# A change to a kernel

A Trainium2 kernel in raw Bass. Each change is traced through the code before it is run; then its result is given, and at the end why.

## The inputs

From the reference program:

~~~python
D_MODEL = 1024
BATCH = 1
SEQ = 256
DEPTH = 1
N_MEM = 256
D_MIX = D_MODEL
DN_HEADS = 4
DN_HEAD_DIM = 128
DN_WIDTH = DN_HEADS * DN_HEAD_DIM
CONV_WIDTH = 4
CHUNK = 64
S5_WIDTH = D_MIX - DN_WIDTH
S5_CH_PER_GROUP = 16
S5_GROUPS = S5_WIDTH // S5_CH_PER_GROUP
S5_STATE = 64
X_HEADS = 4
X_HEAD_DIM = D_MODEL // X_HEADS
D_FF = -(-8 * D_MODEL // (3 * 256)) * 256
EPS = 1e-6
OFF_Q = 0
OFF_K = OFF_Q + DN_WIDTH
OFF_V = OFF_K + DN_WIDTH
OFF_Z = OFF_V + DN_WIDTH
OFF_A = OFF_Z + DN_WIDTH
OFF_B = OFF_A + DN_HEADS
OFF_U = OFF_B + DN_HEADS
D_IN = OFF_U + S5_WIDTH
DEPTH_2 = 2
HEAD_DIM = 64
N_HEADS = D_MODEL // HEAD_DIM
N_SB_HEADS = N_HEADS // 2
N_MOBA_HEADS = N_HEADS - N_SB_HEADS
N_FOX_HEADS = N_HEADS
Q_BLOCK = 128
MOBA_BLOCK = 256
MOBA_TOPK = 3
ROPE_THETA = 10000.0
MEM_LEN = 256
XA_HEADS = 4
XA_HEAD_DIM = 64
XA_DIM = XA_HEADS * XA_HEAD_DIM
D_FF_2 = 2816
CONV_WIDTH_2 = 3
RMS_EPS = 1e-6
NEG_INF = -1e9
N_EVEN = (DEPTH_2 + 1) // 2
N_ODD = DEPTH_2 // 2
def setup_inputs(seed=0):
    out = dict(first_inputs(seed))
    for name, value in second_inputs(seed + 1).items():
        if name != "x":
            out[name + "_2"] = value
    return out
def setup_inputs(seed=0):
    import zlib
    import numpy as np
    out = dict(_drawn_inputs(seed))
    spreads = {}
    factors = {'norm_mix_g': 3.097,
     'dn_norm_g': 4.849,
     's5_a_re': 8.0,
     's5_a_im': 3.014,
     's5_b_re': 4.348,
     's5_b_im': 4.272,
     's5_c_re': 4.276,
     's5_c_im': 4.274,
     's5_log_dt': 3.15,
     's5_b_glu': 8.0,
     'norm_x_g': 8.0,
     'norm_mem_g': 8.0,
     'norm_ffn_g': 3.123,
     'norm_mix_g_2': 3.486,
     'norm_xa_g_2': 8.0,
     'norm_mem_g_2': 8.0,
     'norm_ffn_g_2': 2.951,
     'ffn_conv_b_2': 2.914,
     'final_norm_g_2': 2.791}
    for name, (base, spread) in spreads.items():
        noise = np.random.default_rng([zlib.crc32(name.encode()), seed]).standard_normal(out[name].shape)
        drawn = base * np.exp(spread * noise) if base else spread * noise
        out[name] = __import__('jax').numpy.asarray(drawn.astype(out[name].dtype))
    for name, factor in factors.items():
        out[name] = (out[name] * factor).astype(out[name].dtype)
    return out
~~~

## The kernel

This version passes the check below. Parts that the changes do not touch are left out, as marked.

~~~python
import itertools
from contextlib import ExitStack
import numpy as np
import concourse.bass as bass
from concourse import mybir
P = 128
T = 256
D = 1024
KD = D // P
TT = T // P
F32, F32R, BF16, I32 = mybir.dt.float32, mybir.dt.float32r, mybir.dt.bfloat16, mybir.dt.int32
ACT = mybir.ActivationFunctionType
# ... lines 13 to 15 left out
NF = 22
# ... lines 17 to 147 left out
    half = 32
# ... lines 149 to 155 left out
class Signals:
# ... lines 157 to 159 left out
    def sem(self, label):
        if label not in self.sems:
            self.sems[label] = self.ctx.enter_context(self.nc.semaphore(label))
            self.counts[label] = 0
        return self.sems[label]
    def inc(self, label, *events, by=1):
        sem = self.sem(label)
        self.counts[label] += by
        for e in events:
            assert e not in self.events, e
            self.events[e] = (label, self.counts[label])
        return sem, by
    def at(self, event):
        if self.known is None:
            return self.sem("first_pass"), 1
        label, value = self.known[event]
        return self.sem(label), value
# ... lines 177 to 202 left out
def build(nc, io, known):
    with ExitStack() as ctx:
        sig = Signals(nc, ctx, known)
        inc, at, last = sig.inc, sig.at, sig.last
# ... lines 207 to 218 left out
        H = sb("h", [P, KD, T])
        K1, V1 = sb("k1", [P, KD, T]), sb("v1", [P, TT, D])
        KM, VM = sb("k_mem2", [P, 2, 2, T]), sb("v_mem2", [P, 2, TT, T])
# ... lines 222 to 224 left out
        R, MR1, MR2 = (sb(n, [P, T])[:] for n in ("rstd", "mem_rstd1", "mem_rstd2"))
        RC = sb("rstd_cols", [P, 3, TT])
        SQ = sb("squares", [P, 2, T])
        SMALL = sb("small", [P, 512])
# ... lines 229 to 232 left out
        PS = ctx.enter_context(nc.psum_tensor("banks", [P, 8, 512], F32))
        bank = [PS[:, i, :] for i in range(8)]
# ... lines 235 to 241 left out
                v = v.rearrange("p (a b c) -> p a b c", a=shape[0], b=shape[1])
            return v
        def par(name, i=0, rows=slice(0, P), n=1):
            return PARS[rows, PAR[name] + i:PAR[name] + i + n]
        def con(name, w=None, at_=0, rows=slice(0, P)):
            c = CON[name] + at_
# ... lines 248 to 253 stand in the diff
        def sel(h, lo, n, w=P):
            return CONS[lo:lo + n, CON["ident"] + lo + h:CON["ident"] + lo + h + 1].to_broadcast([n, w])
        def acc(key):
            return bank[ACC_BANK[key]]
        def pair_banks(p):
# ... lines 259 to 263 left out
        def act_ring(name, f):
            return (A, 7 - (NF - 1 - f) % 3) if name == "ffn0" else (B, f % 3)
# ... lines 266 to 308 left out
        QF, KF, VF = area(0, KD, T), area(2048, KD, T), area(4096, TT, D)
        SQM = area(0, KD, T)
# ... lines 311 to 333 left out
        def _(sp):
            sp.dma_start(PARS[:], io["pars"]).then_inc(*inc("pars_landed", "pars", by=16))
            sp.dma_start(H[:], io["x"]).then_inc(*inc("x_landed", "x", by=16))
            for s in range(SLOTS):
# ... lines 338 to 350 left out
                if s == FIRST["ffn0"] + 8:
                    sp.wait_ge(*at(("h", "f0", 0)))
                    sp.dma_start(LATE, io["late"]).then_inc(*inc("late_landed", "late", by=16))
                    sp.dma_start(POSI, io["pos"].to_broadcast([P, T])).then_inc(*inc("pos_landed", "pos", by=16))
# ... lines 355 to 358 left out
            for c in range(4):
                m = slice(2 * c, 2 * c + 2)
                sp.wait_ge(*at(("out", c)))
                sp.dma_start(io["out"][:, m, :], H[:, m, :]).then_inc(*inc("out_stored", ("stored", c), by=16))
            sp.wait_ge(*at(("stored", 3)))
        @block.tensor
        def _(pe):
            mm, tp = nc.tensor.matmul, nc.tensor.transpose
# ... lines 367 to 376 left out
            def three(out, w, x, start, stop, weights_move=False, check=False):
                for n, (wi, xi) in enumerate(((0, 0), (0, 1), (1, 0))):
                    l, r = (x[xi], w[wi]) if weights_move else (w[wi], x[xi])
                    ins = mm(out, l, r, start=start and n == 0, stop=stop and n == 2, skip_group_check=check)
                return ins
            def blocks(s, b, n=1):
                c = slice(b * P, (b + n) * P)
                return WHI[:, ring(s), c], WLO[:, ring(s), c]
            def pair(x, k, cols=slice(0, T)):
                return x[0][:, k, cols], x[1][:, k, cols]
            def raw(s, b, n=1):
                return RAW[:, s % RAW_SLOTS, b * P:(b + n) * P]
            def fm(name, m, x, x_ready, whole_sum=None, sums=None, ahead_of=()):
                K = SHAPE[name][0]
                out = acc_take((name, m))[:, 0:T]
                for n, k in enumerate(MIX_TURN if name == "w_out" else range(K)):
# ... lines 393 to 407 left out
                    if ev:
                        ins.then_inc(*inc("product_done", *ev))
                if m == 0 and whole_sum:
                    whole_mean_square(whole_sum)
            def tok_slot(name, j, x, x_ready, sums=None, middle=None):
# ... lines 413 to 416 left out
                for b in range(8 * j // w, 8 * (j + 1) // w):
# ... lines 418 to 425 left out
                    for tt in range(TT):
# ... lines 427 to 430 left out
                        else:
                            ins = three(out, blocks(s, b * w % 8, w), pair(x, k, cols), k == 0, k == K - 1,
                                        weights_move=True)
                        ev = ([("slot", s)] if b * w % 8 + w == 8 and tt == TT - 1 else [])
                        ev += [(name, nh, tt)] if k == K - 1 else []
                        if ev:
                            ins.then_inc(*inc("product_done", *ev))
                    if nh == 0 and sums:
                        sums(k)
            def mean_square(tag, m, out=None, of=None, by=None):
                pe.wait_ge(*at(("sq", of or tag, m)))
                squares = SQM[:, m, :] if (of or tag) in OWN_SQUARES else SQ[:, sq_slot(tag, m), :]
                ins = mm(bank[2][:, 0:T] if out is None else out, ONES_D[:] if by is None else by, squares,
                         start=m == 0, stop=m == KD - 1)
                ins.then_inc(*inc("sums_done", ("sum", tag, m)))
# ... lines 446 to 643 left out
            def sum_x():
                pe.wait_ge(*at(("ssq", "x", KD - 1)))
                mm(bank[2][:, 0:T], ONES_D[:], SQM[:, 0, :], start=True, stop=True).then_inc(
# ... lines 647 to 725 left out
            def x_turn(h):
                pe.wait_ge(*at(("p", "xa", h)))
                for tt in range(TT):
                    for kt in range(TT):
                        ins = tp(bank[2 + h][:, kt * T + tt * P:kt * T + tt * P + P],
                                 XPROB[:, h % 2, tt, kt * P:(kt + 1) * P], ident)
                ins.then_inc(*inc("turned_done", ("tp", "xa", h)))
            def x_values(h):
# ... lines 734 to 738 left out
                for dt in range(2):
                    for kt in range(TT):
                        c = h * 256 + dt * P
                        ins = mm(o[:, dt * T:(dt + 1) * T], V1[:, kt, c:c + P], XPROBT[:, h % 2, kt, :],
                                 start=kt == 0, stop=kt == TT - 1)
# ... lines 744 to 749 left out
                    x_turn(X_TURN_AT[u])
                if u in X_VALUES_AT:
                    x_values(X_VALUES_AT[u])
            late = lambda k: ("whole", "mem2l", k)
            fm("m_k1", 0, MEM2L, late, ahead_of={2: lambda: x_scores(3), 6: lambda: x_turn(2)})
# ... lines 755 to 760 stand in the diff
                    if f < NF:
                        for g in range(2):
                            out = acc_take((name, 2 * f + g))[:, 0:T]
                            slot_ready(s)
                            for k in range(KD):
# ... lines 766 to 769 left out
                                if name == "ffn0":
                                    w = blocks(s, k)
                                    mm(acc((name, 2 * f + g)), w[0], B_PARTS[:, k, :, :].rearrange("p a b -> p (a b)"),
                                       start=k == 0, stop=False)
                                    ins = mm(out, w[1], BH[:, k, :], start=False, stop=k == KD - 1)
                                else:
# ... lines 776 to 795 stand in the diff
                    for m in range(4 * half, 4 * half + 4):
                        for tt in range(TT):
                            ins = tp(bank[4 + m // 2][:, m % 2 * T + tt * P:m % 2 * T + (tt + 1) * P],
                                     VF[:, tt, m * P:(m + 1) * P], ident)
                        if m % 2:
                            ins.then_inc(*inc("turned_done", (name, "bank", m // 2)))
            ffn("ffn0", "f0")
            def sums_mx0(k):
                pe.wait_ge(*at(("final_weights", 7)))
                mean_square("mx0", k, by=FIN_BOTH[k])
            def pair_turn(tag, p):
                pe.wait_ge(*at(("p", tag, p)))
                for i in range(3):
                    for e, b in enumerate(pair_banks(p)):
                        ins = tp(bank[b][:, i * P:(i + 1) * P], PROB[p % 2][:, e, i * P:(i + 1) * P], ident)
                ins.then_inc(*inc("turned_done", ("tp", tag, p)))
            def pair_values(block_, p, ready, probs):
                pe.wait_ge(*at(ready))
                if p >= 4:
                    for tt in range(TT):
# ... lines 816 to 853 left out
            def sb_cum(p):
# ... lines 855 to 862 left out
                ins.then_inc(*inc("turned_done", ("sb_cum", p)))
# ... lines 864 to 918 left out
            def memory_values_half(j):
# ... lines 920 to 923 left out
                for k in range(4 * j, 4 * j + 4):
                    pe.wait_ge(*at(late(k)))
                    for tt in range(TT):
# ... lines 927 to 930 left out
                        if ev:
                            ins.then_inc(*inc("product_done", *ev))
            def memory_attention(l):
# ... lines 934 to 943 left out
                for h in range(4):
# ... lines 945 to 951 left out
                    ins.then_inc(*inc("turned_done", ("tp", tag, h)))
# ... lines 953 to 969 left out
            def fox_scores(p):
# ... lines 971 to 978 left out
                for e, b in enumerate(pair_banks(p)):
                    pick = FOX_SEL[0:96, 2 * p + e:2 * p + e + 1]
                    for tt in range(TT):
                        out = bank[b][:, tt * P:tt * P + (tt + 1) * P]
                        mm(out, CB[0:96, 0, tt * P:(tt + 1) * P], pick.to_broadcast([96, (tt + 1) * P]),
                           start=False, stop=False, skip_group_check=True)
                        mm(out, pick.to_broadcast([96, P]), CB[0:96, 1, 0:(tt + 1) * P],
# ... lines 986 to 991 left out
            mm(bank[2][:, 0:T], ONES_D[:], SQM[:, 0, :], start=True, stop=True).then_inc(
                *inc("sums_done", ("sum", "mx1", KD - 1)))
            fm("fox_f", 0, A, lambda k: ("a_lo", "mx1", k))
            for u in range(20):
# ... lines 996 to 1000 left out
                if u == 1:
                    rstd_cols("mx1", R)
# ... lines 1003 to 1007 left out
                    p = FOX_VALUES_AT[u]
                    pair_values("fox", p, ("pt", "fox", p), turned[p])
            residual("fox_o", B, lambda k: ("att_in", "fox", k), ahead_of={4: lambda: last_values("fox", "fox")})
            for m in range(2):
                fm("m_q1", m, A, lambda k: ("a_lo", "xa1", k), whole_sum="xa1")
# ... lines 1013 to 1020 stand in the diff
            done = [0]
            def ahead(s):
                while done[0] < ready_by(s):
                    n = SPLIT[done[0]]
                    act.wait_ge(*at(("w_raw", n)))
                    if done[0] >= SPLIT_SLOTS:
                        act.wait_ge(*at(("slot", SPLIT[done[0] - SPLIT_SLOTS])))
                    do(WHI[:, ring(n), :], RAW[:, n % RAW_SLOTS, :], ACT.Copy).then_inc(
                        *inc("w_hi_made", ("w_hi", n)))
                    done[0] += 1
            def ln_exp():
                act.preload_act_table_set("natural_log_exp_and_others")
            def silu_set():
                act.preload_act_table_set("silu_and_others")
            def square(tag, m, src, ready, scale=1.0):
# ... lines 1036 to 1038 left out
                dst = SQM[:, m, :] if tag in OWN_SQUARES else SS if m == 0 and tag in SUMMED else \
                    MEM_SQ[:, sq_slot(tag, m), :] if m == 0 and tag in POOL_SUMMED else SQ[:, sq_slot(tag, m), :]
                do(dst, src, ACT.Square, scale=scale).then_inc(*inc("squares", ("sq", tag, m)))
            def hi(tag, m, x, src, ready, after=None, key="a_hi"):
# ... lines 1043 to 1045 left out
                do(x[0][:, m, :], src, ACT.Copy).then_inc(*inc("input_hi", (key, tag, m)))
            def hi_gained(tag, m, x, src, g, ready):
                act.wait_ge(*at(ready))
                do(x[0][:, m, :], src, ACT.Copy, scale=par(g, m)).then_inc(*inc("input_hi", ("a_hi", tag, m)))
            def rstd(tag, dst, src=None, label=None):
# ... lines 1051 to 1053 left out
                do(dst, bank[2][:, 0:T] if src is None else src, ACT.Ln, bias=eps).then_inc(*inc("rstd", ("r_ln", label)))
                act.wait_ge(*at(("r_ln", label)))
                do(dst, dst, ACT.Exp, scale=-0.5).then_inc(*inc("rstd", ("r", label)))
            def step(ins):
                ins.then_inc(*inc("scalar_step"))
                act.wait_ge(*last("scalar_step"))
            def s5_trig():
                act.wait_ge(*at("s5_turns"))
                do(SMALL[:, 96:112], SMALL[:, 80:96], ACT.Abs).then_inc(*inc("s5_act", "s5_abs"))
# ... lines 1063 to 1065 left out
                do(SMALL[:, 128:144], SMALL[:, 96:112], ACT.Sin, scale=-SIN_2PI, bias=par("half_pi")).then_inc(
# ... lines 1067 to 1069 left out
            do(SMALL[:, 0:16], par("log_dt", n=16), ACT.Exp).then_inc(*inc("s5_act", "s5_dt"))
            do(SMALL[0:4, 504:505], par("a_log", rows=slice(0, 4)), ACT.Exp).then_inc(*inc("s5_act", "exp_a_log"))
# ... lines 1072 to 1080 left out
            do(NCRE, CRE, ACT.Copy, scale=-1.0).then_inc(*inc("s5_act", "s5_ncre"))
            act.wait_ge(*at("c_im"))
            do(CIM, CIM, ACT.Copy, scale=-1.0).then_inc(*inc("s5_act", "s5_cneg"))
# ... lines 1084 to 1089 left out
            def s5_lag0():
                act.wait_ge(*at("s5_lag0_ps"))
                do(LAG0, bank[5][:, 0:P].rearrange("p (a b) -> p a b", a=4), ACT.Copy).then_inc(*inc("s5_act", "s5_lag0"))
            def s5_ncare():
                act.wait_ge(*at("s5_care"))
                do(NCARE, CARE, ACT.Copy, scale=-1.0).then_inc(*inc("s5_act", "s5_ncare"))
            def s5_tables(n):
# ... lines 1097 to 1100 left out
                do(ei_, TR, ACT.Sin, scale=SIN_2PI).then_inc(*inc("s5_act", ("s5_ei", n)))
                do(er_, TR, ACT.Abs).then_inc(*inc("s5_act", ("s5_eabs", n)))
                act.wait_ge(*at(("s5_eabs", n)))
                do(er_, er_, ACT.Sin, scale=-SIN_2PI, bias=half_pi_c).then_inc(*inc("s5_act", ("s5_e", n)))
            def conv_first(c):
                act.wait_ge(*at(("xs", c)))
                do(QKV[:, c, :], XS[:, c % 2, :], ACT.Copy, scale=par("conv_w", 36 + c)).then_inc(
# ... lines 1108 to 1111 left out
            def tok_out(name, nh, dst, i, tts=range(TT)):
                w = min(SHAPE[name][1], 4) * P
                for tt in tts:
                    act.wait_ge(*at((name, nh, tt)))
                    do(dst[:, tt, nh * w:(nh + 1) * w], acc((name, nh, tt))[:, 0:w], ACT.Copy,
                       scale=RC[:, i, tt:tt + 1]).then_inc(
                        *inc("tok_out", (name, "out", nh, tt), ("acc", (name, nh, tt))))
            turn = delta_banks(bank)
            def delta_l2_squares(i):
# ... lines 1121 to 1124 left out
                do(XS, QKV[:, 2 * i:2 * i + 2, :], ACT.Square).then_inc(*inc("delta_act", ("qk_sq", i)))
            def delta_l2_norm(i):
# ... lines 1127 to 1129 left out
                do(RN, turn[("l2", i)][0].rearrange("p (a b) -> p a b", a=2), ACT.Ln, bias=eps_c, scale=-1.0).then_inc(
                    *inc("delta_act", ("free", ("l2", i))))
                act.wait_ge(*last("delta_act"))
                do(RN, RN, ACT.Exp, scale=-0.5).then_inc(*inc("delta_act", ("rn", i)))
            def delta_gate_rows():
                act.wait_ge(*at("ab"))
                do(MEM_SQ[0:4, 0, :], GATE[0:4, 0, :], ACT.Abs, bias=par("dt_bias", rows=slice(0, 4))).then_inc(
                    *inc("delta_act"))
                act.wait_ge(*last("delta_act"))
                do(MEM_SQ[0:4, 0, :], MEM_SQ[0:4, 0, :], ACT.Exp, scale=-1.0).then_inc(*inc("delta_act"))
                act.wait_ge(*last("delta_act"))
                do(MEM_SQ[0:4, 0, :], MEM_SQ[0:4, 0, :], ACT.Ln, bias=one_c[0:4, :]).then_inc(
                    *inc("delta_act", "softplus_ln"))
            def delta_exps():
                for half in range(2):
                    act.wait_ge(*at(("dt_arg", half)))
                    do(DT[:, 4 * half:4 * half + 4, :], DT[:, 4 * half:4 * half + 4, :], ACT.Exp).then_inc(
                        *inc("delta_act", ("dt_exp", half)))
                    b = turn[("gb", half)][0].rearrange("p (a b) -> p a b", a=2)
                    do(E1[:, 2 * half:2 * half + 2, :], b[:, :, P:T], ACT.Exp).then_inc(
                        *inc("delta_act", ("free", ("gb", half))))
                act.wait_ge(*at("col_args"))
                do(SMALL[:, 436:444], SMALL[:, 436:444], ACT.Exp).then_inc(*inc("delta_act", "col_exps"))
# ... lines 1153 to 1160 left out
            def delta_s1():
                act.wait_ge(*at("s1"))
                do(S1, turn["s1"][0].rearrange("p (a b) -> p a b", a=4), ACT.Copy).then_inc(
                    *inc("delta_act", "s1s", ("free", "s1")))
            def delta_ot(c):
# ... lines 1166 to 1168 left out
                do(OT[:, :, c * P:(c + 1) * P], turn[("o", c)][0].rearrange("p (a b) -> p a b", a=4),
                   ACT.Copy).then_inc(*inc("delta_act", ("ot", c), ("free", ("o", c))))
            def delta_o_sq(i):
                act.wait_ge(*at(("ot", 1)))
                do(O_SQ[i], OT[:, i, :], ACT.Square).then_inc(*inc("delta_act", ("o_sq", i)))
            def delta_on(i):
                act.wait_ge(*at(("on", i)))
                do(O_RSTD[i], turn[("on", i)][0][:, 0:T], ACT.Ln, bias=eps_c).then_inc(
                    *inc("delta_act", ("free", ("on", i))))
                act.wait_ge(*last("delta_act"))
                do(O_RSTD[i], O_RSTD[i], ACT.Exp, scale=-0.5).then_inc(*inc("delta_act", ("orn", i)))
            def delta_rhs():
                for half in range(2):
# ... lines 1182 to 1184 left out
                    for i in range(4):
                        h, c = 2 * half + i // 2, i % 2
                        ins = do(RHS[:, 2 * h + c, :], b[:, i * P:(i + 1) * P], ACT.Copy,
                                 scale=SMALL[:, 420 + 8 * c + 4 + h:420 + 8 * c + 5 + h])
                    ins.then_inc(*inc("delta_act", ("rhs", half), ("free", ("vt", half))))
                act.wait_ge(*at("kt"))
                for h in range(4):
                    ins = do(KDEC[:, h, :], turn["kt"][0][:, h * P:(h + 1) * P], ACT.Copy,
                             scale=SMALL[:, 436 + h:437 + h])
                ins.then_inc(*inc("delta_act", "kdec", ("free", "kt")))
            def glu_out(m):
                act.wait_ge(*at(("glu", m)))
                do(SG[:, m, :], acc(("glu", m))[:, 0:T], ACT.Sigmoid,
                   bias=par("b_glu", m)).then_inc(*inc("delta_act", ("sg", m), ("acc", ("glu", m))))
            def gained(tag, m, dst, src, g):
                act.wait_ge(*at(tag if tag == "mem2l" else tag[0:4]))
                do(dst[:, m, :], src[:, m, :], ACT.Copy, scale=par(g, m)).then_inc(
                    *inc("mem_gained", ("whole", tag, m)))
            for s, (name, j) in enumerate(STEPS):
# ... lines 1204 to 1250 left out
                for m in MEM1_AT.get(s, ()):
                    act.wait_ge(*at("mem1"))
                    do(BH[:, m, :], MEM1[:, m, :], ACT.Copy, scale=par("g_mem", m)).then_inc(
# ... lines 1254 to 1297 left out
            def exps(tag, h, key, o, dst, src):
                act.wait_ge(*at(("max", tag, key)))
                for tt in range(TT):
                    ins = do(dst[tt], src[tt], ACT.Exp, bias=SMALL[:, o + 2 * tt + h:o + 2 * tt + h + 1],
                             accum_out=SMALL[:, o + 4 + 2 * tt + h:o + 5 + 2 * tt + h])
                return ins
            def values_hi(tag, p, src, n=1):
                act.wait_ge(*at(("o", tag, p)))
                do((AH if tag == "xa" else BH)[:, p * n:(p + 1) * n, :], src, ACT.Copy).then_inc(*inc("values_hi", ("o_hi", tag, p)))
            def pair_hi(tag, p):
                values_hi(tag, p, values_bank(p)[:, 0:T].unsqueeze(1))
            def x_exps(h):
                if h >= 2:
                    act.wait_ge(*at(("tp", "xa", h - 2)))
                exps("xa", 0, h, 448 + 16 * (h % 2), [XPROB[:, h % 2, tt, :] for tt in range(TT)],
                     [bank[2 + h][:, tt * T:(tt + 1) * T] for tt in range(TT)]).then_inc(
                        *inc("exp_done", ("exp", "xa", h)))
            def x_turned(h):
                act.wait_ge(*at(("tp", "xa", h)))
                if h >= 2:
                    act.wait_ge(*at(("o", "xa", h - 2)))
                do(XPROBT[:, h % 2, :, :], bank[2 + h].rearrange("p (a b) -> p a b", a=2), ACT.Copy).then_inc(
# ... lines 1320 to 1322 left out
            def pair_exps(tag, p):
                if p >= 2 and (tag == "fox" or p >= 6):
                    act.wait_ge(*at(("tp", tag, p - 2)))
# ... lines 1326 to 1329 left out
            def pair_turned(tag, p):
                act.wait_ge(*at(("tp", tag, p)))
# ... lines 1332 to 1334 left out
                do(turned[p], PS[:, b:b + 2, 0:384], ACT.Copy).then_inc(*inc("probs_turned", ("pt", tag, p)))
            def memory_exps(tag, h):
                o = 448 + 16 * (h // 2)
                exps(tag, h % 2, h, o, [MPROB[h // 2][:, h % 2, tt, :] for tt in range(TT)],
                     [bank[2 + h][:, tt * T:(tt + 1) * T] for tt in range(TT)]).then_inc(
                        *inc("exp_done", ("exp", tag, h)))
            def memory_turned(tag, h):
                act.wait_ge(*at(("tp", tag, h)))
                do(MPROBT[h // 2][:, h % 2, :, :], bank[2 + h].rearrange("p (a b) -> p a b", a=2), ACT.Copy).then_inc(
                    *inc("probs_turned", ("pt", tag, h)))
            def memory_attention(tag):
# ... lines 1346 to 1353 left out
                if tag == "xa0":
                    for tt in range(TT):
                        act.wait_ge(*at(("m_v1", 0, tt)))
                        do(VM[:, 1, tt, :], acc(("m_v1", 0, tt))[:, 0:T], ACT.Copy, scale=RC[:, 2, tt:tt + 1]).then_inc(
# ... lines 1358 to 1379 left out
            def rope_angles():
# ... lines 1381 to 1384 left out
                do(COS, COS, ACT.Sin, scale=-1.0, bias=half_pi_c).then_inc(*inc("rope_act", "cos"))
            def ffn(name, tag, tag_next, g_next, conv=None):
# ... lines 1387 to 1389 left out
                for f in range(NF + 1):
                    if f < NF:
                        for g in range(2):
                            ahead(s)
                            s += 1
                            if conv is not None:
# ... lines 1396 to 1398 left out
                                do(FC[:, 2 * (f % 2) + g, :], FS[:, 2 * (f % 3) + g, :], ACT.Identity,
                                   scale=par(f"cw{conv}", 88 + g * NF + f), bias=par(f"cb{conv}", g * NF + f)).then_inc(
# ... lines 1401 to 1408 left out
                    if f == NF - 2:
# ... lines 1410 to 1413 left out
                    s += len(down_after(f))
                    if f < NF:
                        if name == "ffn0" and f == 12:
                            rope_angles()
                        act.wait_ge(*at(("fa", tag, f)))
                        if f >= 3:
# ... lines 1420 to 1429 stand in the diff
                        *inc("ffn_rows", (name, "rows_out", half, 0)))
                for m in range(KD):
                    if g_next:
                        hi_gained(tag_next, m, A, H[:, m, :], g_next, ("h", tag_next, m))
                    square(tag_next, m, H[:, m, :], ("h", tag_next, m))
                    if tag_next in NEXT_V and m in (3, 5, 7):
                        ahead(SLOT[NEXT_V[tag_next], (m - 3) // 2])
                ahead(SLOT[NEXT_V[tag_next], 3] if tag_next in NEXT_V else s)
                if g_next:
                    ln_exp()
                if tag_next == "mx0":
                    rstd("mx0", MR1[HALF[0], :], bank[2][HALF[0], 0:T], label="fin1")
                else:
                    rstd(tag_next, R)
# ... lines 1444 to 1446 left out
            do(second, second, ACT.Ln, bias=con("eps", 1, rows=HALF[0])).then_inc(*inc("rstd", "mx0_ln"))
            act.wait_ge(*at("mx0_ln"))
            do(second, second, ACT.Exp, scale=-0.5).then_inc(*inc("rstd", "mx0_second"))
            def sb_logs(p):
# ... lines 1451 to 1456 left out
                do(a, a, ACT.Exp, scale=-1.0).then_inc(*inc("sb_act"))
                act.wait_ge(*last("sb_act"))
                do(a, a, ACT.Ln, bias=one_c).then_inc(*inc("sb_act", ("sb_ln", p)))
            def sb_weights(p):
                act.wait_ge(*at(("sb_arg", p)))
                do(SBA[p % 2], SBA[p % 2], ACT.Exp).then_inc(*inc("sb_act", ("sb_a", p)))
# ... lines 1463 to 1491 left out
            do(CK[0:96, :], CK[0:96, :], ACT.Exp, scale=-1.0).then_inc(*inc("rope_act"))
            act.wait_ge(*last("rope_act"))
            do(CK[0:96, :], CK[0:96, :], ACT.Ln, bias=one_c[0:96, :]).then_inc(*inc("rope_act", "fox_ln"))
            for u in range(1, 20):
                ahead(SLOT[unit("fox", u)])
                if u == 2:
                    act.wait_ge(*at(("rc", "mx1")))
                    tok_out("fox_v", 0, VF, 0)
# ... lines 1500 to 1505 left out
            tok_out("fox_v", 1, VF, 0, (0,))
            for p in range(4, 8):
                pair_hi("fox", p)
            residual("fox_o", "xa1", "g2_xa1")
            plain("m_q1")
# ... lines 1511 to 1516 stand in the diff
            done = [0]
            def ahead(s):
                while done[0] < ready_by(s):
                    n = SPLIT[done[0]]
                    if not lo_on_pool(n):
# ... lines 1522 to 1526 left out
            def step(ins, *events, label="vector_step"):
                ins.then_inc(*inc(label, *events))
                dve.wait_ge(*last(label))
            def lo_gained(tag, m, x, src, g):
                dve.wait_ge(*at(("a_hi", tag, m)))
                v.scalar_tensor_tensor(x[1][:, m, :], src, par(g, m), x[0][:, m, :].bitcast(F32),
# ... lines 1533 to 1539 left out
            den = SMALL[:, 224:240]
            a_re, a_im = par("a_re", n=16), par("a_im", n=16)
            v.tensor_tensor(den, a_re, a_re, ALU.mult)
            v.tensor_tensor(SMALL[:, 208:224], a_im, a_im, ALU.mult)
            er, fr = SMALL[:, 16:32], SMALL[:, 64:80]
# ... lines 1545 to 1555 left out
            for m in range(KD):
                v.tensor_scalar(XG[:, m, :], H[:, m, :], par("g_mix", m), None, ALU.mult).then_inc(
# ... lines 1558 to 1562 left out
            for m in (2, 4, 6):
                dve.wait_ge(*at(("sq", "x", m + 1)))
                step(v.tensor_tensor(SQM[:, 0:2, :], SQM[:, 0:2, :], SQM[:, m:m + 2, :], ALU.add))
            v.tensor_tensor(SQM[:, 0, :], SQM[:, 0, :], SQM[:, 1, :], ALU.add).then_inc(
# ... lines 1567 to 1639 left out
            def s5_y(g):
                dve.wait_ge(*at(("s5_c", g)))
                halves = lambda x: x.rearrange("p (t k) -> p t k", t=2)
                v.scalar_tensor_tensor(YS[:, g, :].rearrange("p (k t) -> p t k", t=2), halves(U[:, g, :]),
                                       par("s5_d", g), halves(bank[2][:, T:2 * T]), ALU.mult, ALU.add).then_inc(*inc("s5_vec", ("s5_y", g)))
# ... lines 1645 to 1654 left out
            def w_in_out(m):
# ... lines 1656 to 1669 left out
                elif m < 20:
                    v.tensor_tensor(dst, acc(t)[:, 0:T], R[:], ALU.mult).then_inc(*inc("w_in_out", ev, ("acc", t)))
                else:
                    v.tensor_tensor(GATE[0:4, 0, :], acc(t)[0:4, 0:T], R[0:4, :], ALU.mult)
                    v.tensor_tensor(GATE[32:36, 1, :], acc(t)[32:36, 0:T], R[32:36, :], ALU.mult).then_inc(
# ... lines 1675 to 1679 left out
            def scaled(name, m, dst, r, scale=1.0):
                t = (name, m)
                dve.wait_ge(*at((name, m)))
                v.scalar_tensor_tensor(dst, acc(t)[:, 0:T], scale, r, ALU.mult, ALU.mult).then_inc(
# ... lines 1684 to 1892 left out
            def square_sum(tag, m):
                if m and tag in SUMMED and tag not in SUMMED_BY_POOL:
                    dve.wait_ge(*at(("sq", tag, m)))
# ... lines 1896 to 1930 left out
            def head_norm(tag, key, prob, o, e):
# ... lines 1932 to 1935 left out
                v.tensor_tensor(prob, prob, r.unsqueeze(2).to_broadcast([P, 2, T]), ALU.mult).then_inc(
# ... lines 1937 to 1945 left out
            def pair_max(tag, p):
# ... lines 1947 to 1951 left out
                v.tensor_reduce(SMALL[:, o + 2:o + 4], PS[:, b:b + 2, P:384], AX.X, ALU.max, negate=True).then_inc(
# ... lines 1953 to 1981 left out
            def v_out(block_):
                name = f"{block_}_v"
                dve.wait_ge(*at((name, 1, 1)))
                v.tensor_scalar(VF[:, 1, 512:1024], acc((name, 1, 1)), RC[:, 0, 1:2], None, ALU.mult).then_inc(
# ... lines 1986 to 2012 left out
            def ffn(name, tag, tag_next, g_next, conv=None):
# ... lines 2014 to 2016 left out
                for f in range(NF + 1):
                    if f < NF:
                        for g in range(2):
# ... lines 2020 to 2026 left out
                            if conv is None:
                                step(v.tensor_reduce(x, acc(t).rearrange("p (h t) -> p t h", h=2), AX.X, ALU.add), ("acc", t),
                                     label="ffn_halves")
                                v.tensor_tensor(x, x, R[:], ALU.mult).then_inc(*inc("ffn_scaled", ("fs", tag, f, g)))
                            else:
                                v.tensor_tensor(x, acc(t)[:, 0:T], R[:], ALU.mult).then_inc(
# ... lines 2033 to 2035 left out
                            if conv is not None:
                                c = FC[:, 2 * (f % 2) + g, :]
                                dve.wait_ge(*at(("fc", tag, f, g)))
                                step(v.scalar_tensor_tensor(c[:, 1:T], x[:, 0:T - 1], par(f"cw{conv}", 44 + g * NF + f),
                                                            c[:, 1:T], ALU.mult, ALU.add), label="ffn_conv")
                                v.scalar_tensor_tensor(c[:, 2:T], x[:, 0:T - 2], par(f"cw{conv}", g * NF + f),
# ... lines 2042 to 2054 left out
                    if f == NF - 2:
                        ahead(s)
                    if f < NF and down_after(f):
# ... lines 2058 to 2061 left out
                    if name == "ffn0" and f == 11:
                        rope_args()
                    if f < NF:
                        dve.wait_ge(*at(("act_hi", tag, f)))
                        x, place = act_ring(name, f)
                        v.tensor_tensor(x[1][:, place, :], FA[:, f % 2, :], x[0][:, place, :].bitcast(F32),
# ... lines 2068 to 2073 stand in the diff
                        *inc("ffn_rows_dve", (name, "rows_out", half, 1)))
                for m in range(KD):
                    if m % 2 == 0:
                        dve.wait_ge(*at((name, "bank", m // 2)))
                    step(v.tensor_tensor(H[:, m, :], H[:, m, :], bank[4 + m // 2][:, m % 2 * T:m % 2 * T + T], ALU.add),
                         ("h", tag_next, m), label="h_made")
                    if g_next and m:
                        lo_gained(tag_next, m - 1, A, H[:, m - 1, :], g_next)
                    if tag_next in NEXT_V and m in (2, 4, 6):
                        ahead(s - 1 + (m - 2) // 2)
                if g_next:
                    lo_gained(tag_next, KD - 1, A, H[:, KD - 1, :], g_next)
                if tag_next in NEXT_V:
                    ahead(SLOT[NEXT_V[tag_next], 2])
            def final_weights():
                for some, n, first in ((area(15488, 7, P), 7, 0), (area(18432, 1, P), 1, 7)):
                    v.memset(some[:, :, 0:64], 1.0 / D)
                    v.tensor_copy(some[:, :, 64:128], G_FIN2[:, first:first + n].unsqueeze(2).to_broadcast([P, n, 64])).then_inc(
# ... lines 2092 to 2123 left out
            def sb_keep_past(p):
# ... lines 2125 to 2130 left out
                v.tensor_tensor(M, M, sb_keep.unsqueeze(1).to_broadcast([P, 2, 384]), ALU.mult).then_inc(
                    *inc("sb_vec", ("sb_sp", p)))
            def sb_arg(p):
                b = pair_banks(p)[0]
                dve.wait_ge(*at(("sb_cum", p)))
                v.scalar_tensor_tensor(SBA[p % 2], PS[:, b:b + 2, 0:384], 0.0,
                                       sb_neg.unsqueeze(1).to_broadcast([P, 2, 384]), ALU.min, ALU.add).then_inc(
# ... lines 2138 to 2187 left out
            for i in range(3):
                r = slice(32 * i, 32 * i + 32)
                v.tensor_copy(FOX_SEL[r, :], CONS[r, CON["ident"] + 32 * i:CON["ident"] + 32 * i + 16])
# ... lines 2191 to 2209 left out
                    pair_lo("fox", FOX_VALUES_AT[u - 1])
            v_out("fox")
            for p in range(4, 8):
                pair_lo("fox", p)
            residual("fox_o", "xa1", "g2_xa1")
            plain("m_q1", QF, "xa1", 0.125)
# ... lines 2216 to 2230 stand in the diff
            def step(ins, *events):
                ins.then_inc(*inc("pool_step", *events))
                pool.wait_ge(*last("pool_step"))
            pool.wait_ge(*at("pars"))
            dt, er, th, f = (SMALL[:, 16 * i:16 * i + 16] for i in range(4))
            turns, _, sin_, cos_, sinh_ = (SMALL[:, 80 + 16 * i:96 + 16 * i] for i in range(5))
            a_re, a_im = par("a_re", n=16), par("a_im", n=16)
# ... lines 2238 to 2245 left out
            nr, ni, cr, ci, den = (SMALL[:, 160 + 16 * i:176 + 16 * i] for i in range(5))
            mag = SMALL[:, 240:256]
# ... lines 2248 to 2253 left out
            g.tensor_scalar(SMALL[:, 272:288], nr, 1.0, None, ALU.add)
            g.tensor_tensor(SMALL[:, 256:272], mag, mag, ALU.mult)
# ... lines 2256 to 2276 left out
            for m in range(1, KD):
                for i, tag in enumerate(("mem2", "mem1")):
                    pool.wait_ge(*at(("sq", tag, m)))
# ... lines 2280 to 2286 left out
            def square_sum(tag, m):
                pool.wait_ge(*at(("sq", tag, m)))
# ... lines 2289 to 2301 left out
    for half in range(2):
# ... lines 2303 to 2404 left out
    def put(name, x, rows=P):
# ... lines 2406 to 2452 left out
~~~

## The check

Each version is built for the chip and then run in the instruction-level simulator with its race detector on. The run must end, and the outputs must be finite and agree with the reference within bounds. A version can fail by a data race, a semaphore race, a deadlock, NaN or inf, wrong values, a read of memory that it has not written, or a refusal by the build. The simulator fills memory that was never written with NaN and refuses most reads of bytes that still belong to an earlier tile.

## Change 1, to the kernel above

~~~diff
--- before.py
+++ after.py
@@ -248,6 +248,7 @@
             return CONS[rows, c:c + w]
         HALF = (slice(0, 64), slice(64, 128))
         G_FIN2 = SMALL[:, 484:492]
+        ROW_SMALL = SMALL[:, 0:16]
         FIN_BOTH = [area(15488, 7, P)[:, i, :] for i in range(7)] + [area(18432, P)]
         ident = con("ident", P)
         eps_c, one_c, half_pi_c = con("eps", 1), con("one", 1), con("half_pi", 1)
@@ -755,6 +756,23 @@
             x_values(2)
             fm("m_k1", 1, MEM2L, late, ahead_of={2: lambda: x_turn(3), 6: lambda: x_values(3)})
             residual("x_o", A, lambda k: ("att_in", "xa", k))
+            def rows_of_h():
+                pe.wait_ge(*at(("h", "f2", KD - 1)))
+                for half in range(2):
+                    for tt in range(TT):
+                        for k in range(4):
+                            ins = tp(bank[4 + 2 * half + tt][:, k * P:(k + 1) * P],
+                                     H[:, 4 * half + k, tt * P:(tt + 1) * P], ident)
+                        ins.then_inc(*inc("turned_done", ("h_rows", half, tt)))
+            def rows_turned():
+                for tt in range(TT):
+                    for half in range(2):
+                        pe.wait_ge(*at(("row_scaled", tt, half)))
+                        for m in range(4 * half, 4 * half + 4):
+                            ins = tp(bank[4 * tt + m // 2][:, m % 2 * P:(m % 2 + 1) * P],
+                                     VF[:, tt, m * P:(m + 1) * P], ident)
+                            if m % 2:
+                                ins.then_inc(*inc("turned_done", ("fin_turned", tt, m // 2)))
             def ffn(name, tag):
                 s = FIRST[name]
                 for f in range(NF + 1):
@@ -776,20 +794,29 @@
                                     ins = three(out, blocks(s, k), pair(A, k), k == 0, k == KD - 1)
                             ins.then_inc(*inc("product_done", ("slot", s), (name, f, g)))
                             s += 1
+                            if name == "ffn2" and f == 0 and g == 0:
+                                rows_of_h()
                             if f == 0 and g == 0 and tag not in SUMMED_BY_POOL:
                                 whole_mean_square(tag)
                     for d in down_after(f):
                         slot_ready(s)
                         pe.wait_ge(*at(("act_lo", tag, d)))
-                        for half in range(2):
-                            for tt in range(TT):
-                                ins = three(bank[4 + 2 * half + tt], blocks(s, 4 * half, 4),
-                                            pair(*act_ring(name, d), slice(tt * P, (tt + 1) * P)), d == 0, f == NF, weights_move=True)
-                            if f == NF and half == 0:
+                        by_token = name == "ffn2" and f == NF
+                        for half, tt in ((0, 0), (1, 0), (0, 1), (1, 1)) if by_token else ((0, 0), (0, 1), (1, 0), (1, 1)):
+                            if name == "ffn2" and d == 0:
+                                pe.wait_ge(*at(("h_rows_out", half, tt)))
+                            ins = three(bank[4 + 2 * half + tt], blocks(s, 4 * half, 4),
+                                        pair(*act_ring(name, d), slice(tt * P, (tt + 1) * P)), d == 0, f == NF, weights_move=True)
+                            if by_token and (half, tt) != (1, 1):
+                                ins.then_inc(*inc("product_done", (name, "row", tt, half)))
+                            if f == NF and not by_token and (half, tt) == (0, 1):
                                 ins.then_inc(*inc("product_done", (name, "rows", 0)))
                         ins.then_inc(*inc("product_done", ("slot", s), (name, "down", d),
-                                                      *([(name, "rows", 1)] if f == NF else [])))
+                                          *([(name, "row", 1, 1) if by_token else (name, "rows", 1)] if f == NF else [])))
                         s += 1
+                if name == "ffn2":
+                    rows_turned()
+                    return
                 for half in range(2):
                     for tt in range(TT):
                         pe.wait_ge(*at((name, "rows_out", half, tt)))
@@ -1013,8 +1040,6 @@
             memory_attention(1)
             residual("m_o1", B, lambda k: ("att_in", "xa1", k))
             ffn("ffn2", "f2")
-            for m in range(KD):
-                mean_square("fin2", m)
         @block.scalar
         def _(act):
             do = nc.scalar.activation
@@ -1420,10 +1445,16 @@
                             act.wait_ge(*at((name, "down", f - 3)))
                         x, place = act_ring(name, f)
                         do(x[0][:, place, :], FA[:, f % 2, :], ACT.Copy).then_inc(*inc("ffn_act_hi", ("act_hi", tag, f)))
+                    if name == "ffn2" and f == 0:
+                        for half in range(2):
+                            for tt in range(TT):
+                                act.wait_ge(*at(("h_rows", half, tt)))
+                                do(VF[:, tt, 512 * half:512 * (half + 1)], bank[4 + 2 * half + tt], ACT.Copy).then_inc(
+                                    *inc("ffn_rows", ("h_rows_out", half, tt)))
                     if f == NF - 1:
                         ahead(s - 1)
-                if not g_next:
-                    ln_exp()
+                if name == "ffn2":
+                    return
                 for half in range(2):
                     act.wait_ge(*at((name, "rows", half)))
                     do(VF[:, 0, 512 * half:512 * (half + 1)], bank[4 + 2 * half], ACT.Copy).then_inc(
@@ -1511,6 +1542,28 @@
             memory_attention("xa1")
             residual("m_o1", "f2", "g2_ffn1")
             ffn("ffn2", "f2", "fin2", None, conv=1)
+            ln_exp()
+            for tt in range(TT):
+                for half in range(2):
+                    act.wait_ge(*at(("row_sum", tt, half)))
+                    c = 2 * tt + half
+                    step(do(SQM[:, 2 * c:2 * c + 2, :].rearrange("p a b -> p (a b)"), VF[:, tt, 512 * half:512 * (half + 1)],
+                            ACT.Square, scale=1.0 / 32, accum_out=ROW_SMALL[:, c:c + 1]))
+                    if half == 0:
+                        do(ROW_SMALL[:, 4 + tt:5 + tt], ROW_SMALL[:, c:c + 1], ACT.Identity, bias=eps_c).then_inc(
+                            *inc("scalar_step"))
+                step(do(ROW_SMALL[:, 6 + tt:7 + tt], ROW_SMALL[:, 2 * tt + 1:2 * tt + 2], ACT.Ln,
+                        bias=ROW_SMALL[:, 4 + tt:5 + tt]))
+                do(ROW_SMALL[:, 8 + tt:9 + tt], ROW_SMALL[:, 6 + tt:7 + tt], ACT.Exp, scale=-0.5).then_inc(
+                    *inc("rstd", ("r_row", tt)))
+            for tt in range(TT):
+                for c in (1, 3):
+                    act.wait_ge(*at(("fin_turned", tt, c)))
+                    for m in (2 * c, 2 * c + 1):
+                        ins = do(H[:, m, tt * P:(tt + 1) * P], bank[4 * tt + c][:, m % 2 * P:(m % 2 + 1) * P],
+                                 ACT.Copy, scale=par("g2_fin", m))
+                    if tt == 1:
+                        ins.then_inc(*inc("out_made", ("out", c)))
         @block.vector
         def _(dve):
             v = nc.vector
@@ -2068,6 +2121,8 @@
                                         ALU.subtract).then_inc(*inc("ffn_act_lo", ("act_lo", tag, f)))
                     if f == NF - 1:
                         ahead(s - 1)
+                if name == "ffn2":
+                    return
                 for half in range(2):
                     dve.wait_ge(*at((name, "rows", half)))
                     v.tensor_copy(VF[:, 1, 512 * half:512 * (half + 1)], bank[5 + 2 * half]).then_inc(
@@ -2216,15 +2271,27 @@
             memory_attention("xa1")
             residual("m_o1", "f2", "g2_ffn1")
             ffn("ffn2", "f2", "fin2", None, conv=1)
-            for m in range(KD):
-                dve.wait_ge(*at(("sq", "fin2", m)))
-                ins = v.tensor_scalar(H[:, m, :], H[:, m, :], par("g2_fin", m), None, ALU.mult)
-            step(ins, "fin2_gained", label="h_made")
-            dve.wait_ge(*at(("r", "fin2")))
-            for c in range(4):
-                m = slice(2 * c, 2 * c + 2)
-                v.tensor_tensor(H[:, m, :], H[:, m, :], R.unsqueeze(1).to_broadcast([P, 2, T]), ALU.mult).then_inc(
-                    *inc("h_made", ("out", c)))
+            for tt in range(TT):
+                for half in range(2):
+                    dve.wait_ge(*at(("ffn2", "row", tt, half)))
+                    row = VF[:, tt, 512 * half:512 * (half + 1)]
+                    step(v.tensor_tensor(row, row, bank[4 + 2 * half + tt], ALU.add), ("row_sum", tt, half),
+                         label="h_made")
+            for tt in range(TT):
+                dve.wait_ge(*at(("r_row", tt)))
+                for half in range(2):
+                    row = VF[:, tt, 512 * half:512 * (half + 1)]
+                    v.tensor_scalar(row, row, ROW_SMALL[:, 8 + tt:9 + tt], None, ALU.mult).then_inc(
+                        *inc("h_made", ("row_scaled", tt, half)))
+            for tt in range(TT):
+                for c in (0, 2):
+                    dve.wait_ge(*at(("fin_turned", tt, c)))
+                    for m in (2 * c, 2 * c + 1):
+                        ins = v.tensor_scalar(H[:, m, tt * P:(tt + 1) * P],
+                                              bank[4 * tt + c][:, m % 2 * P:(m % 2 + 1) * P],
+                                              par("g2_fin", m), None, ALU.mult)
+                    if tt == 1:
+                        ins.then_inc(*inc("h_made", ("out", c)))
         @block.gpsimd
         def _(pool):
             g = nc.gpsimd
~~~

### Trace

**1. The hunks.**
- `ROW_SMALL = SMALL[:, 0:16]` is a new name for old columns.
- PE gains `rows_of_h` (H to banks 4 to 7, event `h_rows`) and `rows_turned` (VF to banks 0 to 7, event `fin_turned`).
- PE `ffn`: `rows_of_h` is called at ffn2 f=0 g=0. The down products wait on `h_rows_out` at d=0. The last trip runs by token, with `row` events. ffn2 then returns early.
- PE loses the `fin2` mean squares.
- ACT `ffn`: copies banks 4 to 7 into VF at f=0 and returns before the row copies.
- ACT tail: squares with `accum_out`, Ln, Exp, then gained copies of c=1,3 into H, on the new label `out_made`.
- DVE `ffn` returns early. Its tail adds rows, scales them and copies c=0,2 into H.

**2. Are banks 4 to 7 free at f=0?** `rows_of_h` waits on `("h", "f2", KD - 1)`, whereas these banks were formerly first written at down d=0. Memory attention reads banks 2 to 5 on ACT. Those reads feed the `m_o1` products, which feed the residual that makes h, so the wait lies behind them. The ffn2 accumulators cannot sit in banks 4 to 7 from down d=0 on, because the down sums occupy these from there; at f=0 they likely do not either. The map `ACC_BANK` itself is left out. The transposes write (half 0, tt 0) to bank 4, (0,1) to 5, (1,0) to 6 and (1,1) to 7, four blocks of 128 columns each, filling 512. The inc on k=3 covers the earlier three, since the Trainium skill's TensorE page states that matmuls complete in program order.

**3. Does the early copy deadlock?** ACT at f=0 first waits on `("fa", tag, 0)`, which needs f0 g0 and g1. PE issues `rows_of_h` between those two and needs only h, which A already needed for k=7. ACT then waits on `h_rows` and gives `h_rows_out`. PE waits for that at d=0, after `act_lo` 0, which follows the `act_hi` that ACT issued before these copies. There is no cycle.

**4. PSUM order at d=0.** The wait `("h_rows_out", half, tt)` precedes the first product into bank 4+2·half+tt, and ACT's copy reads exactly that bank. The product begins with `start=True` over 512 columns, so the old transpose is overwritten. At d=1 and later the wait is skipped, and accumulation continues in the same bank.

**5. Last trip.** With f=NF the order is (0,0),(1,0),(0,1),(1,1) as (half, tt). The events are `row` (0,0),(0,1),(1,0) as (tt, half), then (1,1) on the closing inc. The name is registered once only if `down_after(NF)` holds one d. The old `(name, "rows", 0)` under `f == NF` would have met the same assert, so it does. DVE waits in that same order. For ffn0, `by_token` is false and the old order and events return.

**6. What do the early returns drop?** ACT's final `ahead(s)` is skipped. It stood after the waits on `(name, "rows", half)`, which need every slot's split weights, so no split needed by these products remained for it. DVE's tail `ahead` calls apply only for `NEXT_V`. The `fin2` squares, sums and `R` were produced and consumed only in printed lines now removed together. `if not g_next: ln_exp()` also goes for the other ffn calls; ffn0's `g_next` is in a line left out. Where it is set, the later `if g_next: ln_exp()` stands.

**7. VF held for the whole of ffn2.** This is the largest change of lifetime: VF is area(4096..6143), previously written only after the last product. Does FS, FC, FA or the B ring overlap it? Their placement is in lines left out and stays unknown. No printed area overlaps it during ffn2: SQM is 0 to 2047 and KF 2048 to 4095. The older readers of VF in fox attention lie behind h of f2.

**8. Row sums.** DVE adds VF row (tt, half) and bank 4+2·half+tt into VF: one PSUM input and one SBUF input, which is legal. ACT's write of VF reaches DVE through `h_rows_out`, PE, `row`. PE writes other banks meanwhile, so there is no collision.

**9. Norm arithmetic.** For tt=0, c=0 and 1: Square with scale 1/32 sums 512 values into column c, giving half of the mean over 1024. Identity adds eps into column 4. Ln reads column 1 with bias column 4, writing 6, and Exp writes 8. For tt=1 the columns are 2, 3, 5, 7 and 9. None overlap.

Is Identity's output visible to Ln? Its inc raises `scalar_step`, and the half-1 `step` waits on `last("scalar_step")`, which counts it. The `step` after Ln covers Exp's read. Columns 0 to 15 held dt for the early S5 work; the printed attention offsets at this end begin at 448.

The dump into SQM pairs 0-1, 2-3, 4-5, 6-7 lies in area 0 to 2047. Whatever ffn2 kept there was consumed before the last `row` product, so WAR is ordered through `row_sum`.

**10. Scaling.** DVE waits on `("r_row", tt)`, which follows ACT's stepped squares of both halves, so the in-place write of VF has no ACT reader left. DVE's own earlier write was stepped. The scalar `[P,1]` is fp32.

**11. Turning back.** PE waits on `row_scaled`. For tt=0, m=0..3 go to banks 0 and 1, m=4..7 to banks 2 and 3. Those held ffn accumulators, bank 2's sum and, in bank 3, an `m_o1` product, all read before DVE reached this tail. For tt=1 the banks are 4 to 7, whose readers are the four row sums. DVE stepped those before either scaling, so `row_scaled` (1,0) implies all four. Output columns m%2·128 agree with the readers' slices.

**12. Output.** ACT takes c=1,3 and DVE c=0,2, distinct banks, each after `fin_turned` for both m. The tt=1 inc on m=2c+1 closes chunk c, and the tt=0 writes stand earlier on that same FIFO queue. SP waits on `("out", 0..3)`, each made once: `h_made` by DVE, `out_made` by ACT alone. H's old readers, PE's `rows_of_h` included, lie far behind. Copy with `scale=par("g2_fin", m)` gives x·rstd·g per feature, in the old layout.

**13. Weighing.** No fault appears in the printed lines. The riskiest new access is VF across ffn2; the written bytes are ordered by `h_rows_out` and `row`, but an overlap with hidden ffn buffers would yield wrong values or a race. Next comes the early use of banks 4 to 7, closed by `pe.wait_ge(*at(("h", "f2", KD - 1)))`. The forecast is a pass, with the hidden area layout as the reserve.

Verdict before the run: it passes the check (chance of passing: 77 in 100).

### Result

The version passed the check. It also gave the right result on a Trainium2 chip.

## Why change 1 passed

A near version failed with a data race:

~~~text
PsumBankConflict: PSUM bank conflict (core 0): PE WRITE(banks) and the earlier DVE READ(banks) both use PSUM bank 0, partitions 0-31, and nothing orders them: the earlier instruction is DVE instruction #1515 and engine PE is only synchronized with DVE instructions through #1512.
Prior Instruction I-15662 : DVE TensorScalarPtr out=[dt.float32@h_set+256:[[2048, 128], [1, 128]]] in=[dt.float32@banks_set+256:[[4096, 128], [1, 128]], dt.float32@pars_set+105:[[581, 128], [1, 1]]] op0=AluOpType.mult reverse0=False op1=AluOpType.bypass reverse1=False apply_transpose=False is_tensor_scalar_addr=False is_scalar_tensor_tensor=False is_tensor_tensor_scan=False negate_second_output=False 
[cut]
~~~

From that version to this one:

~~~diff
--- before.py
+++ after.py
@@ -770,5 +770,5 @@
                         pe.wait_ge(*at(("row_scaled", tt, half)))
                         for m in range(4 * half, 4 * half + 4):
-                            ins = tp(bank[m // 2][:, m % 2 * T + tt * P:m % 2 * T + (tt + 1) * P],
+                            ins = tp(bank[4 * tt + m // 2][:, m % 2 * P:(m % 2 + 1) * P],
                                      VF[:, tt, m * P:(m + 1) * P], ident)
                             if m % 2:
@@ -1561,5 +1561,5 @@
                     act.wait_ge(*at(("fin_turned", tt, c)))
                     for m in (2 * c, 2 * c + 1):
-                        ins = do(H[:, m, tt * P:(tt + 1) * P], bank[c][:, m % 2 * T + tt * P:m % 2 * T + (tt + 1) * P],
+                        ins = do(H[:, m, tt * P:(tt + 1) * P], bank[4 * tt + c][:, m % 2 * P:(m % 2 + 1) * P],
                                  ACT.Copy, scale=par("g2_fin", m))
                     if tt == 1:
@@ -2289,5 +2289,5 @@
                     for m in (2 * c, 2 * c + 1):
                         ins = v.tensor_scalar(H[:, m, tt * P:(tt + 1) * P],
-                                              bank[c][:, m % 2 * T + tt * P:m % 2 * T + (tt + 1) * P],
+                                              bank[4 * tt + c][:, m % 2 * P:(m % 2 + 1) * P],
                                               par("g2_fin", m), None, ALU.mult)
                     if tt == 1:
~~~

The break was closest in `rows_turned`. PE transposes tt=1 while DVE and ACT still read the tt=0 results, and its only wait there is `("row_scaled", tt, half)`, which DVE gives before its gained reads begin. No event tells PE that those reads are over.

The line that keeps it right is `bank[4 * tt + m // 2]`: tt=0 fills banks 0 to 3 and tt=1 banks 4 to 7, so PE never rewrites a bank under read. The earlier readers of banks 4 to 7, the four row sums, are stepped before any scaling, so `row_scaled` covers them.

The near version used `bank[m // 2]` with `tt * P` inside the bank, putting both tokens in one bank at disjoint columns. Its message names DVE #1515 reading bank 0 at column 256 into H at 256, which is m=1, tt=0. PE is synchronized only through #1512. The PE write is likely a tt=1 transpose of m=0 or m=1, as the message does not name that instruction.

The deciding rule is in the message and in the Trainium skill's PSUM page: a bank and quadrant must be ordered between engines, whatever the columns. The near version on a chip: not run.

The trace in hindsight. The forecast was right. Step 11 decided it, placing tt=1 in banks 4 to 7 behind the stepped row sums; step 12 separated ACT from DVE. Neither said that PE's tt=1 writes have no wait on the tt=0 gained reads, so that only separate banks protect them; step 13 weighed VF and the early use of banks 4 to 7 and did not list this.

Step 6 is false in "printed lines now removed together": ACT's `square(tag_next, ...)` and `rstd(tag_next, R)` still stand and are skipped by `return`.

Step 9's reason for the SQM dump does not hold: the first dump waits only on `("row_sum", 0, 0)`, which follows the first `row` product, so consumption before the last one would not order it.

Steps 2, 7, 9 and 11 leaned on left-out lines for accumulator banks, ffn buffers, the old contents of SQM and the readers of banks 0 to 3. The pass settles these doubts for the simulator, and the chip gave the right result.

To carry over. When a tail turns tokens through PSUM in two rounds, check whether PE waits for the first round's readers; if it does not, the second round must use other banks or quadrants, since disjoint columns of one bank and quadrant still conflict.
